# A change to a kernel

A Trainium2 kernel in Tile. Each change is traced through the code before it is run; then its result is given, and at the end why.

## The inputs

From the reference program:

~~~python
D_MODEL = 2048
BATCH = 1
SEQ = 512
DEPTH = 1
CHUNK = 64
N_MIXERS = 4
N_CONV_LAYERS = len(range(0, DEPTH, N_MIXERS))
N_POOL_LAYERS = len(range(1, DEPTH, N_MIXERS))
N_ATT_LAYERS = len(range(2, DEPTH, N_MIXERS))
N_SSM_LAYERS = len(range(3, DEPTH, N_MIXERS))
D_FF = 4 * D_MODEL
CONV_WIDTH = 3
POOL_WINDOWS = (2, 4, 8, 16)
N_POOL_GROUPS = len(POOL_WINDOWS)
POOL_GROUP = D_MODEL // N_POOL_GROUPS
ATT_HEAD_DIM = 128
ATT_HEADS = D_MODEL // ATT_HEAD_DIM
ATT_LEFT_CHUNKS = 8
ATT_PAD = ATT_LEFT_CHUNKS * CHUNK
ATT_BAND = ATT_PAD + CHUNK
REL_CLIP = 256
MASK_VALUE = -1e30
SSM_GROUP = 16
SSM_GROUPS = D_MODEL // SSM_GROUP
SSM_STATE = 64
SSM_BLOCK = 16
SSM_N_BLOCKS = SSM_GROUPS // SSM_BLOCK
DT_MIN = 1e-3
DT_MAX = 1e-1
RMS_EPS = 1e-6
kernel_name = 'interleaved_hybrid_streaming_encoder'
_drawn_inputs = setup_inputs
def setup_inputs(seed: int = 0) -> dict:
    key = jax.random.key(seed)
    ks = jax.random.split(key, 32)
    f32 = jnp.float32
    def nrm(k, shape, scale):
        return jax.random.normal(k, shape, f32) * scale
    nA, nB, nC, nD = N_CONV_LAYERS, N_POOL_LAYERS, N_ATT_LAYERS, N_SSM_LAYERS
    G, N = SSM_GROUPS, SSM_STATE
    inv_d = D_MODEL ** -0.5
    return {
        'x': nrm(ks[0], (BATCH, SEQ, D_MODEL), 1.0),
        'norm_mix': 1.0 + nrm(ks[1], (DEPTH, D_MODEL), 0.02),
        'norm_mlp': 1.0 + nrm(ks[2], (DEPTH, D_MODEL), 0.02),
        'mlp_w1': nrm(ks[3], (DEPTH, D_MODEL, D_FF), inv_d),
        'mlp_w2': nrm(ks[4], (DEPTH, D_FF, D_MODEL), D_FF ** -0.5),
        'conv_w_in': nrm(ks[5], (nA, D_MODEL, 3 * D_MODEL), inv_d),
        'conv_w': nrm(ks[6], (nA, CONV_WIDTH, D_MODEL), CONV_WIDTH ** -0.5),
        'conv_w_out': nrm(ks[7], (nA, D_MODEL, D_MODEL), inv_d),
        'pool_w_in': nrm(ks[8], (nB, D_MODEL, D_MODEL), inv_d),
        'pool_w_group': nrm(ks[9], (nB, N_POOL_GROUPS, POOL_GROUP, POOL_GROUP), POOL_GROUP ** -0.5),
        'pool_scale': 1.0 + nrm(ks[10], (nB, D_MODEL), 0.1),
        'att_w_qkv': nrm(ks[11], (nC, D_MODEL, 3 * D_MODEL), inv_d),
        'att_q_norm': 1.0 + nrm(ks[12], (nC, ATT_HEAD_DIM), 0.02),
        'att_k_norm': 1.0 + nrm(ks[13], (nC, ATT_HEAD_DIM), 0.02),
        'att_rel_bias': nrm(ks[14], (nC, ATT_HEADS, 2 * REL_CLIP + 1), 0.5),
        'att_w_out': nrm(ks[15], (nC, D_MODEL, D_MODEL), inv_d),
        'ssm_a_re': -0.5 + nrm(ks[16], (nD, G, N), 0.01),
        'ssm_a_im': math.pi * jnp.arange(N, dtype=f32) + nrm(ks[17], (nD, G, N), 0.01),
        'ssm_log_dt': jax.random.uniform(ks[18], (nD, G), f32, math.log(DT_MIN), math.log(DT_MAX)),
        'ssm_b_re': nrm(ks[19], (nD, G, N, SSM_GROUP), (2 * SSM_GROUP) ** -0.5),
        'ssm_b_im': nrm(ks[20], (nD, G, N, SSM_GROUP), (2 * SSM_GROUP) ** -0.5),
        'ssm_c_re': nrm(ks[21], (nD, G, SSM_GROUP, N), (2 * N) ** -0.5 * 4.0),
        'ssm_c_im': nrm(ks[22], (nD, G, SSM_GROUP, N), (2 * N) ** -0.5 * 4.0),
        'ssm_d': nrm(ks[23], (nD, D_MODEL), 1.0),
        'ssm_w_glu': nrm(ks[24], (nD, D_MODEL, 2 * D_MODEL), inv_d),
    }
def setup_inputs(seed=0):
    import zlib
    import numpy as np
    out = dict(_drawn_inputs(seed))
    spreads = {}
    factors = {'norm_mlp': 3.657}
    for name, (base, spread) in spreads.items():
        noise = np.random.default_rng([zlib.crc32(name.encode()), seed]).standard_normal(out[name].shape)
        drawn = base * np.exp(spread * noise) if base else spread * noise
        out[name] = __import__('jax').numpy.asarray(drawn.astype(out[name].dtype))
    for name, factor in factors.items():
        out[name] = (out[name] * factor).astype(out[name].dtype)
    return out
~~~

## The kernel

This version passes the check below.

~~~python
from contextlib import ExitStack
import concourse.bass as bass
import concourse.tile as tile
from concourse import mybir
from concourse.masks import make_identity
from concourse._compat import with_exitstack
F32 = mybir.dt.float32
F32R = mybir.dt.float32r
AF = mybir.ActivationFunctionType
ALU = mybir.AluOpType
P = 128
D = 2048
S = 512
DFF = 8192
KT = D // P
NP = KT // 2
HS = S // 2
GC = 256
XC = 512
NG = D // GC
NCH = DFF // D
QK = 4
WARM = 22
RING = 3
RMS_EPS = 1e-6
Y11, T1, T2, Y22, T3, Y21, T4 = range(7)
X11, S1, S2, S4, S3, X12, X22 = range(7)
@with_exitstack
def trunk_kernel(
    ctx: ExitStack,
    tc: tile.TileContext,
    x: bass.AP,
    norm_mix: bass.AP,
    norm_mlp: bass.AP,
    mlp_w1: bass.AP,
    mlp_w2: bass.AP,
    conv_w_in: bass.AP,
    conv_w: bass.AP,
    conv_w_out: bass.AP,
    out: bass.AP,
):
    nc = tc.nc
    x, out = x[0], out[0]
    w_in, w_out = conv_w_in[0], conv_w_out[0]
    w1, w2 = mlp_w1[0], mlp_w2[0]
    act, dve, pe = nc.scalar, nc.vector, nc.tensor
    dram = ctx.enter_context(tc.tile_pool(name="dram", bufs=1, space=bass.MemoryType.DRAM))
    cst = ctx.enter_context(tc.tile_pool(name="cst", bufs=1))
    wp = ctx.enter_context(tc.tile_pool(name="wp", bufs=2))
    psum = ctx.enter_context(tc.tile_pool(name="psum", bufs=8, space=bass.MemoryType.PSUM))
    x_res = dram.tile([NG, P, 2 * S], F32, name="x_res")
    x_mid = [dram.tile([NG, P, 2 * S], F32, name=f"x_mid{i}") for i in range(NCH)]
    t_mid = dram.tile([NP, P, 4, HS], F32, name="t_mid")
    hidden = [dram.tile([NP, P, 8, HS], F32, name=f"hidden{i}") for i in range(NCH)]
    cst.tile([P, 224], F32, name="lead")
    ident = cst.tile([P, P], F32, name="ident")
    ones = cst.tile([P, P], F32, name="ones")
    rows = cst.tile([5 * KT, P], F32, name="rows")
    par = cst.tile([P, P], F32, name="par")
    rbc = cst.tile([P, S], F32, name="rbc")
    ssq = cst.tile([P, S], F32, name="ssq")
    def gain(which, kt):
        return par[:, which * KT + kt : which * KT + kt + 1]
    def tap(i, kt):
        return par[:, (2 + i) * KT + kt : (2 + i) * KT + kt + 1]
    def split(hi, lo, src):
        act.copy(hi, src)
        dve.tensor_tensor(out=lo, in0=src, in1=hi.bitcast(F32), op=ALU.subtract)
    def bank():
        return psum.tile([P, S], F32, tag="acc", name="acc")
    def squares(xk, first, pool):
        if first:
            act.activation(ssq, xk, AF.Square)
        else:
            sq = pool.tile([P, S], F32, tag="sq", name="sq")
            act.activation(sq, xk, AF.Square)
            dve.tensor_tensor(out=ssq, in0=ssq, in1=sq, op=ALU.add)
    def token_factors(pool):
        total = bank()
        pe.matmul(total, ones, ssq, start=True, stop=True)
        m = pool.tile([P, S], F32, tag="sq", name="m")
        t = pool.tile([P, S], F32, tag="sq", name="t")
        dve.tensor_scalar(m, total, 1.0 / D, RMS_EPS, op0=ALU.mult, op1=ALU.add)
        act.activation(t, m, AF.Sqrt)
        dve.reciprocal(rbc, t)
        dve.tensor_tensor(out=t, in0=rbc, in1=rbc, op=ALU.mult)
        dve.tensor_tensor(out=t, in0=t, in1=m, op=ALU.mult)
        dve.tensor_scalar(t, t, -0.5, 1.5, op0=ALU.mult, op1=ALU.add)
        dve.tensor_tensor(out=rbc, in0=rbc, in1=t, op=ALU.mult)
    def load(w, r0, c0):
        r = wp.tile([P, KT, GC], F32, tag="r", name="r")
        for k in range(0, KT, QK):
            src = w[r0 + k * P : r0 + (k + QK) * P, c0 : c0 + GC]
            nc.sync.dma_start(r[:, k : k + QK, :], src.rearrange("(k p) c -> p k c", p=P))
        return r
    def operand(src, shape):
        hi = wp.tile(shape, F32R, tag="whi", name="whi", bufs=RING)
        lo = wp.tile(shape, F32R, tag="wlo", name="wlo", bufs=RING)
        split(hi, lo, src)
        return hi, lo
    def unit(acc, r, k0, a_hi, a_lo, k_first=False):
        hi, lo = operand(r[:, k0 : k0 + QK, :], [P, QK, GC])
        js, ks = range(2), range(QK)
        for j, k in [(j, k) for k in ks for j in js] if k_first else [(j, k) for j in js for k in ks]:
            cs = slice(j * P, (j + 1) * P)
            a, b = a_hi[:, k0 + k, :], a_lo[:, k0 + k, :]
            first, last = k0 + k == 0, k0 + k == KT - 1
            pe.matmul(acc[j], hi[:, k, cs], a, start=first, stop=False)
            pe.matmul(acc[j], hi[:, k, cs], b, start=False, stop=False)
            pe.matmul(acc[j], lo[:, k, cs], a, start=False, stop=last)
    def plain(w, c0, a_hi, a_lo):
        acc = [bank() for _ in range(2)]
        r = load(w, 0, c0)
        for k0 in range(0, KT, QK):
            unit(acc, r, k0, a_hi, a_lo)
        return acc
    def quarters(r):
        v = r.rearrange("p (k h) c -> p k h c", h=2)
        x11, x12, x21, x22 = v[:, :, 0, :P], v[:, :, 1, :P], v[:, :, 0, P:], v[:, :, 1, P:]
        shape = [P, NP, P]
        s_a = wp.tile(shape, F32, tag="s", name="s")
        s_b = wp.tile(shape, F32, tag="s", name="s")
        def tt(o, a, b, op=ALU.subtract):
            dve.tensor_tensor(out=o, in0=a, in1=b, op=op)
        tt(s_a, x21, x22, ALU.add)
        yield X11, operand(x11, shape)
        tt(s_b, s_a, x11)
        yield S1, operand(s_a, shape)
        yield S2, operand(s_b, shape)
        tt(s_a, x12, s_b)
        yield S4, operand(s_a, shape)
        tt(x21, x11, x21)
        yield S3, operand(x21, shape)
        yield X12, operand(x12, shape)
        yield X22, operand(x22, shape)
    def fast(r, forms, c):
        bx, by, bz = (bank()[:, :HS] for _ in range(3))
        sums = {X11: bx, S1: bz, S2: bx, S4: bz, S3: bx, X12: by, X22: bx}
        t0, t1 = slice(0, HS), slice(HS, S)
        for i, (hi, lo) in quarters(r):
            acc = sums[i]
            f_hi, f_lo = forms[i]
            for k in range(NP):
                first, last = k == 0 and i in (X11, S1, X12), k == NP - 1
                pe.matmul(acc, hi[:, k, :], f_hi[:, k, :], start=first, stop=False, skip_group_check=True)
                pe.matmul(acc, hi[:, k, :], f_lo[:, k, :], start=False, stop=False, skip_group_check=True)
                pe.matmul(acc, lo[:, k, :], f_hi[:, k, :], start=False, stop=last, skip_group_check=True)
            if i == X11:
                act.copy(c[:, 0, t0], acc)
            elif i == S1:
                act.copy(c[:, 1, t1], acc)
            elif i == S2:
                act.copy(c[:, 0, t1], acc)
            elif i == X22:
                act.copy(c[:, 1, t0], acc)
            else:
                o = {S4: c[:, 0, t1], S3: c[:, 1, t1], X12: c[:, 0, t0]}[i]
                dve.tensor_tensor(out=o, in0=acc, in1=o, op=ALU.add)
    def differences(q):
        for o, a, b in ((4, 1, 0), (5, 3, 4), (6, 3, 1), (7, 2, 5)):
            dve.tensor_tensor(out=q[:, o, :], in0=q[:, a, :], in1=q[:, b, :], op=ALU.subtract)
    PLACE = {Y11: 0, Y21: 2, Y22: 3, T1: 4, T2: 5, T3: 6, T4: 7}
    es_h = ExitStack()
    hp = es_h.enter_context(tc.tile_pool(name="hp", bufs=1))
    h_hi = hp.tile([P, KT, S], F32R, name="h_hi")
    h_lo = hp.tile([P, KT, S], F32R, name="h_lo")
    cw = es_h.enter_context(tc.tile_pool(name="cw", bufs=2))
    dve.memset(ones, 1.0)
    dve.memset(rows, 0.0)
    make_identity(nc, ident)
    act.dma_start(rows[:KT], norm_mix[0].rearrange("(k p) -> k p", p=P))
    act.dma_start(rows[KT : 2 * KT], norm_mlp[0].rearrange("(k p) -> k p", p=P))
    act.dma_start(rows[2 * KT :], conv_w[0].rearrange("t (k p) -> (t k) p", p=P))
    warm = bank()
    for _ in range(WARM):
        pe.matmul(warm[:, :P], ones, ones, start=True, stop=True)
    pc = bank()
    pe.transpose(pc[:, : 5 * KT], rows, ident[: 5 * KT, : 5 * KT])
    dve.tensor_copy(par[:, : 5 * KT], pc[:, : 5 * KT])
    parts = [D, 2 * D, 0]
    acc_n = [[bank() for _ in range(2)] for _ in range(2)]
    r_n = [wp.tile([P, KT, GC], F32, tag="r", name="r") for _ in range(2)]
    XK = XC // P
    with tc.tile_pool(name="xin", bufs=2, side="right", reuse_waits="tile") as xin:
        for c in range(D // XC):
            xn = xin.tile([P, S // P, XC], F32, tag="xn", name="xn")
            for b in range(S // P):
                nc.sync.dma_start(
                    xn[:, b, :], x[b * P : (b + 1) * P, c * XC : (c + 1) * XC]
                )
            for i in range(2):
                src = w_in[c * XC : (c + 1) * XC, parts[i] : parts[i] + GC]
                nc.sync.dma_start(
                    r_n[i][:, c * XK : (c + 1) * XK, :], src.rearrange("(k p) c -> p k c", p=P)
                )
            for j in range(0, XK, 2):
                xs = xin.tile([P, 2, S], F32, tag="xs", name="xs")
                for i in range(2):
                    kt = c * XK + j + i
                    pt = bank()
                    for b in range(S // P):
                        pe.transpose(
                            pt[:, b * P : (b + 1) * P], xn[:, b, (j + i) * P : (j + i + 1) * P], ident
                        )
                    act.activation(h_hi[:, kt, :], pt, AF.Copy, scale=gain(0, kt))
                    dve.scalar_tensor_tensor(
                        out=h_lo[:, kt, :], in0=pt, scalar=gain(0, kt),
                        in1=h_hi[:, kt, :].bitcast(F32), op0=ALU.mult, op1=ALU.subtract,
                    )
                    dve.tensor_copy(xs[:, i, :], pt)
                    squares(xs[:, i, :], kt == 0, cw)
                nc.sync.dma_start(x_res[(c * XK + j) // 2], xs.rearrange("p i t -> p (i t)"))
            for i in range(2):
                unit(acc_n[i], r_n[i], c * XK, h_hi, h_lo, k_first=c == 0)
        token_factors(cw)
    with tc.tile_pool(name="gp", bufs=1, side="right", reuse_waits="tile") as gp:
        g_hi = gp.tile([P, KT, S], F32R, name="g_hi")
        g_lo = gp.tile([P, KT, S], F32R, name="g_lo")
        pad = 16
        for n in range(NG):
            def part(i):
                if n == 0 and i < 2:
                    return acc_n[i]
                return plain(w_in, parts[i] + n * GC, h_hi, h_lo)
            acc_c = part(0)
            us = []
            for j in range(2):
                u = cw.tile([P, pad + S], F32, tag="u", name="u")
                dve.memset(u[:, pad - 2 : pad], 0.0)
                dve.tensor_tensor(out=u[:, pad:], in0=acc_c[j], in1=rbc, op=ALU.mult)
                us.append(u)
            acc_v = part(1)
            cvs = []
            for j in range(2):
                kt, u = n * 2 + j, us[j]
                cv = cw.tile([P, S], F32, tag="cv", name="cv")
                dve.tensor_tensor(out=cv, in0=acc_v[j], in1=rbc, op=ALU.mult)
                dve.tensor_tensor(out=u[:, pad:], in0=u[:, pad:], in1=cv, op=ALU.mult)
                act.activation(cv, u[:, pad - 2 : pad - 2 + S], AF.Copy, scale=tap(0, kt))
                for i in (1, 2):
                    dve.scalar_tensor_tensor(
                        out=cv, in0=u[:, pad - 2 + i : pad - 2 + i + S], scalar=tap(i, kt), in1=cv,
                        op0=ALU.mult, op1=ALU.add,
                    )
                dve.tensor_tensor(out=cv, in0=cv, in1=rbc, op=ALU.mult)
                cvs.append(cv)
            acc_b = part(2)
            for j in range(2):
                kt, cv = n * 2 + j, cvs[j]
                dve.tensor_tensor(out=cv, in0=acc_b[j], in1=cv, op=ALU.mult)
                split(g_hi[:, kt, :], g_lo[:, kt, :], cv)
        es_h.close()
        fa = ctx.enter_context(tc.tile_pool(name="fa", bufs=1, reuse_waits="tile"))
        def form(pool, i):
            return tuple(
                pool.tile([P, NP, HS], F32R, tag=f"f{n}{i}", name=f"f{n}") for n in ("hi", "lo")
            )
        forms = {i: form(fa, i) for i in (Y11, Y21, Y22)}
        with tc.tile_pool(name="ow", bufs=2, reuse_waits="tile") as ow:
            for n in range(NG):
                xt = ow.tile([P, 2, S], F32, tag="xt", name="xt")
                nc.sync.dma_start(xt.rearrange("p i t -> p (i t)"), x_res[n])
                acc = plain(w_out, n * GC, g_hi, g_lo)
                q = ow.tile([P, 8, HS], F32, tag="q", name="q")
                for j in range(2):
                    xk = xt[:, j, :]
                    dve.tensor_tensor(out=xk, in0=acc[j], in1=xk, op=ALU.add)
                    act.activation(
                        q[:, 2 * j : 2 * j + 2, :].rearrange("p h t -> p (h t)"), xk, AF.Copy,
                        scale=gain(1, 2 * n + j),
                    )
                nc.sync.dma_start(x_mid[0][n], xt.rearrange("p i t -> p (i t)"))
                for i in (Y11, Y21, Y22):
                    hi, lo = forms[i]
                    split(hi[:, n, :], lo[:, n, :], q[:, PLACE[i], :])
                differences(q)
                nc.sync.dma_start(t_mid[n], q[:, 4:, :])
                for j in range(2):
                    squares(xt[:, j, :], n + j == 0, ow)
    fb = ctx.enter_context(tc.tile_pool(name="fb", bufs=1, side="right", reuse_waits="tile"))
    home = {i: fa if i in (Y11, Y21, Y22) else fb for i in range(7)}
    def read(i, src, pool):
        f = pool.tile([P, NP, HS], F32, tag="q", name="f")
        nc.sync.dma_start(f, src.rearrange("k p t -> p k t"))
        made = form(home[i], i)
        split(*made, f)
        return made
    with tc.tile_pool(name="mw", bufs=2, reuse_waits="tile") as mw:
        for i, k in ((T1, 0), (T2, 1), (T3, 2), (T4, 3)):
            forms[i] = read(i, t_mid[:, :, k, :], mw)
        token_factors(mw)
        for n in range(DFF // GC):
            c = mw.tile([P, 2, S], F32, tag="c", name="c")
            fast(load(w1, 0, n * GC), forms, c)
            r = rbc.unsqueeze(1).to_broadcast([P, 2, S])
            dve.scalar_tensor_tensor(out=c, in0=c, scalar=0.0, in1=r, op0=ALU.max, op1=ALU.mult)
            q = mw.tile([P, 8, HS], F32, tag="q", name="q")
            act.activation(
                q[:, :4, :].rearrange("p q t -> p (q t)"), c.rearrange("p i t -> p (i t)"), AF.Square
            )
            differences(q)
            nc.sync.dma_start(hidden[n // NP][n % NP], q)
    with tc.tile_pool(name="vw", bufs=2, reuse_waits="tile") as vw:
        def finish(n, c):
            o = vw.tile([P, S // P, GC], F32, tag="o", name="o", bufs=1)
            for b in range(0, S // P, 2):
                pt = bank()
                for i in range(2):
                    for j in range(2):
                        pe.transpose(
                            pt[:, i * GC + j * P : i * GC + (j + 1) * P],
                            c[:, j, (b + i) * P : (b + i + 1) * P], ident,
                        )
                act.copy(o[:, b : b + 2, :].rearrange("p b c -> p (b c)"), pt)
            act.dma_start(out[:, n * GC : (n + 1) * GC].rearrange("(b p) c -> p b c", p=P), o)
        done = None
        for ch in range(NCH):
            for i in range(7):
                forms[i] = read(i, hidden[ch][:, :, PLACE[i], :], vw)
            for n in range(NG):
                xt = vw.tile([P, 2, S], F32, tag="xt", name="xt")
                nc.sync.dma_start(xt.rearrange("p i t -> p (i t)"), x_mid[ch][n])
                c = vw.tile([P, 2, S], F32, tag="c", name="c")
                fast(load(w2, ch * D, n * GC), forms, c)
                dve.tensor_tensor(out=c, in0=c, in1=xt, op=ALU.add)
                if ch < NCH - 1:
                    nc.sync.dma_start(x_mid[ch + 1][n], c.rearrange("p i t -> p (i t)"))
                else:
                    if done:
                        finish(*done)
                    done = n, c
        finish(*done)
_INS = [
    "x", "norm_mix", "norm_mlp", "mlp_w1", "mlp_w2", "conv_w_in", "conv_w", "conv_w_out",
]
_OUTS = [((1, S, D), "float32")]
def kernel(**inputs):
    import numpy as _np
    import concourse.bacc as _bacc
    import concourse.tile as _tile
    from concourse import mybir as _mybir
    from concourse.bass_utils import run_bass_kernel_spmd as _run
    nc = _bacc.Bacc("TRN2", target_bir_lowering=False, num_devices=1, dynamic_dma_scratch_size=1024)
    arrays, args = {}, []
    for name in _INS:
        a = _np.ascontiguousarray(inputs[name])
        arrays[f"in_{name}_dram"] = a
        args.append(nc.dram_tensor(f"in_{name}_dram", a.shape, _mybir.dt.from_np(a.dtype), kind="ExternalInput").ap())
    for i, (shape, dtype) in enumerate(_OUTS):
        dt = _mybir.dt.from_np(_np.dtype(dtype))
        args.append(nc.dram_tensor(f"out_{i}_dram", shape, dt, kind="ExternalOutput").ap())
    with _tile.TileContext(nc) as tc:
        trunk_kernel(tc, *args)
    r = _run(nc, [arrays], core_ids=[0])
    got = tuple(r.results[0][f"out_{i}_dram"] for i in range(len(_OUTS)))
    return got[0]
~~~

## The check

Each version is built for the chip and then run in the instruction-level simulator with its race detector on. The run must end, and the outputs must be finite and agree with the reference within bounds. A version can fail by a data race, a semaphore race, a deadlock, NaN or inf, wrong values, a read of memory that it has not written, or a refusal by the build. The simulator fills memory that was never written with NaN and refuses most reads of bytes that still belong to an earlier tile. Tile gives a tile its slot at its first write; tiles of one tag take their slots in the order in which the code first writes them, while other ready work may be reordered; a deadlock over slots is found when the kernel is built.

## Change 1, to the kernel above

~~~diff
--- before.py
+++ after.py
@@ -22,8 +22,11 @@
 QK = 4
 WARM = 22
 RING = 3
+LEAD = 2
 RMS_EPS = 1e-6
-Y11, T1, T2, Y22, T3, Y21, T4 = range(7)
+Y11, T1, T2, Y22, T3, Y21, T4, Y12 = range(8)
+PLACE = {Y11: 0, Y12: 1, Y21: 2, Y22: 3, T1: 4, T2: 5, T3: 6, T4: 7}
+HOME = {Y11: 0, Y12: 1, T1: 1, Y21: 2, Y22: 3}
 X11, S1, S2, S4, S3, X12, X22 = range(7)
 @with_exitstack
 def trunk_kernel(
@@ -50,15 +53,23 @@
     psum = ctx.enter_context(tc.tile_pool(name="psum", bufs=8, space=bass.MemoryType.PSUM))
     x_res = dram.tile([NG, P, 2 * S], F32, name="x_res")
     x_mid = [dram.tile([NG, P, 2 * S], F32, name=f"x_mid{i}") for i in range(NCH)]
-    t_mid = dram.tile([NP, P, 4, HS], F32, name="t_mid")
+    gated = dram.tile([NP, P, 8, HS], F32, name="gated")
+    normed = dram.tile([NP, P, 8, HS], F32, name="normed")
     hidden = [dram.tile([NP, P, 8, HS], F32, name=f"hidden{i}") for i in range(NCH)]
-    cst.tile([P, 224], F32, name="lead")
     ident = cst.tile([P, P], F32, name="ident")
     ones = cst.tile([P, P], F32, name="ones")
-    rows = cst.tile([5 * KT, P], F32, name="rows")
     par = cst.tile([P, P], F32, name="par")
     rbc = cst.tile([P, S], F32, name="rbc")
     ssq = cst.tile([P, S], F32, name="ssq")
+    cst.tile([P, 80], F32, name="ahead")
+    quart = [cst.tile([P, 4, NP, HS], F32R, name=f"q_{n}") for n in ("hi", "lo")]
+    sums = [cst.tile([P, 2, NP, HS], F32R, name=f"t_{n}") for n in ("hi", "lo")]
+    cst.tile([P, 16], F32, name="behind")
+    last_sum = [cst.tile([P, NP, HS], F32R, name=f"u_{n}") for n in ("hi", "lo")]
+    def form(i):
+        if i == T4:
+            return last_sum
+        return [quart[n][:, HOME[i]] if i in HOME else sums[n][:, i == T3] for n in range(2)]
     def gain(which, kt):
         return par[:, which * KT + kt : which * KT + kt + 1]
     def tap(i, kt):
@@ -68,18 +79,10 @@
         dve.tensor_tensor(out=lo, in0=src, in1=hi.bitcast(F32), op=ALU.subtract)
     def bank():
         return psum.tile([P, S], F32, tag="acc", name="acc")
-    def squares(xk, first, pool):
-        if first:
-            act.activation(ssq, xk, AF.Square)
-        else:
-            sq = pool.tile([P, S], F32, tag="sq", name="sq")
-            act.activation(sq, xk, AF.Square)
-            dve.tensor_tensor(out=ssq, in0=ssq, in1=sq, op=ALU.add)
-    def token_factors(pool):
+    def token_factors(tile):
         total = bank()
         pe.matmul(total, ones, ssq, start=True, stop=True)
-        m = pool.tile([P, S], F32, tag="sq", name="m")
-        t = pool.tile([P, S], F32, tag="sq", name="t")
+        m, t = tile("m"), tile("t")
         dve.tensor_scalar(m, total, 1.0 / D, RMS_EPS, op0=ALU.mult, op1=ALU.add)
         act.activation(t, m, AF.Sqrt)
         dve.reciprocal(rbc, t)
@@ -98,22 +101,17 @@
         lo = wp.tile(shape, F32R, tag="wlo", name="wlo", bufs=RING)
         split(hi, lo, src)
         return hi, lo
-    def unit(acc, r, k0, a_hi, a_lo, k_first=False):
-        hi, lo = operand(r[:, k0 : k0 + QK, :], [P, QK, GC])
+    def plain_operand(r, k0):
+        return operand(r[:, k0 : k0 + QK, :], [P, QK, GC])
+    def plain_products(acc, w, k0, k_first):
+        hi, lo = w
         js, ks = range(2), range(QK)
         for j, k in [(j, k) for k in ks for j in js] if k_first else [(j, k) for j in js for k in ks]:
-            cs = slice(j * P, (j + 1) * P)
-            a, b = a_hi[:, k0 + k, :], a_lo[:, k0 + k, :]
-            first, last = k0 + k == 0, k0 + k == KT - 1
-            pe.matmul(acc[j], hi[:, k, cs], a, start=first, stop=False)
+            cs, kt = slice(j * P, (j + 1) * P), k0 + k
+            a, b = (quart[i][:, kt % 2 * 2 : kt % 2 * 2 + 2, kt // 2, :] for i in range(2))
+            pe.matmul(acc[j], hi[:, k, cs], a, start=kt == 0, stop=False)
             pe.matmul(acc[j], hi[:, k, cs], b, start=False, stop=False)
-            pe.matmul(acc[j], lo[:, k, cs], a, start=False, stop=last)
-    def plain(w, c0, a_hi, a_lo):
-        acc = [bank() for _ in range(2)]
-        r = load(w, 0, c0)
-        for k0 in range(0, KT, QK):
-            unit(acc, r, k0, a_hi, a_lo)
-        return acc
+            pe.matmul(acc[j], lo[:, k, cs], a, start=False, stop=kt == KT - 1)
     def quarters(r):
         v = r.rearrange("p (k h) c -> p k h c", h=2)
         x11, x12, x21, x22 = v[:, :, 0, :P], v[:, :, 1, :P], v[:, :, 0, P:], v[:, :, 1, P:]
@@ -122,66 +120,247 @@
         s_b = wp.tile(shape, F32, tag="s", name="s")
         def tt(o, a, b, op=ALU.subtract):
             dve.tensor_tensor(out=o, in0=a, in1=b, op=op)
-        tt(s_a, x21, x22, ALU.add)
-        yield X11, operand(x11, shape)
-        tt(s_b, s_a, x11)
-        yield S1, operand(s_a, shape)
-        yield S2, operand(s_b, shape)
-        tt(s_a, x12, s_b)
-        yield S4, operand(s_a, shape)
-        tt(x21, x11, x21)
-        yield S3, operand(x21, shape)
-        yield X12, operand(x12, shape)
-        yield X22, operand(x22, shape)
-    def fast(r, forms, c):
-        bx, by, bz = (bank()[:, :HS] for _ in range(3))
-        sums = {X11: bx, S1: bz, S2: bx, S4: bz, S3: bx, X12: by, X22: bx}
+        add = {
+            S1: lambda: tt(s_a, x21, x22, ALU.add),
+            S2: lambda: tt(s_b, s_a, x11),
+            S4: lambda: tt(s_a, x12, s_b),
+            S3: lambda: tt(x21, x11, x21),
+        }
+        src = {X11: x11, S1: s_a, S2: s_b, S4: s_a, S3: x21, X12: x12, X22: x22}
+        return add, {i: lambda t=t: operand(t, shape) for i, t in src.items()}
+    def differences(q):
+        def tt(o, a, b):
+            dve.tensor_tensor(out=q[:, o, :], in0=q[:, a, :], in1=q[:, b, :], op=ALU.subtract)
+        tt(slice(4, 8, 2), slice(1, 4, 2), slice(0, 2))
+        tt(5, 3, 4)
+        tt(7, 2, 5)
+    steps = []
+    between = {}
+    def at(i, fn, *args):
+        between.setdefault(i, []).append((fn, args))
+    loads = []
+    def new_block(w, r0, c0, n):
+        box = {"start": len(steps), "end": len(steps) + n}
+        at(loads[-2]["end"] - LEAD - 1 if len(loads) > 1 else -1, lambda: box.update(r=load(w, r0, c0)))
+        loads.append(box)
+        return box
+    def tile_c(box):
+        box["c"] = mw.tile([P, 2, S], F32, tag="c", name="c")
+        return box["c"]
+    def plain(w, r0, c0):
+        box = new_block(w, r0, c0, KT // QK)
+        def multiply(op, k0):
+            if k0 == 0:
+                box["acc"] = [bank() for _ in range(2)]
+            plain_products(box["acc"], op, k0, k_first=True)
+        def out(k0):
+            if k0 == KT - QK:
+                c = tile_c(box)
+                for j in range(2):
+                    act.copy(c[:, j, :], box["acc"][j])
+        for k0 in range(0, KT, QK):
+            steps.append((
+                lambda: None,
+                lambda k0=k0: plain_operand(box["r"], k0),
+                lambda op, k0=k0: multiply(op, k0),
+                lambda k0=k0: out(k0),
+            ))
+        return box
+    def fast(w, r0, c0, late=False):
+        box = new_block(w, r0, c0, 7)
         t0, t1 = slice(0, HS), slice(HS, S)
-        for i, (hi, lo) in quarters(r):
-            acc = sums[i]
-            f_hi, f_lo = forms[i]
+        def add(i):
+            if "made" not in box:
+                box["made"] = quarters(box["r"])
+            box["made"][0].get(i, lambda: None)()
+        def multiply(op, i):
+            if i == X11:
+                bx, by, bz = (bank()[:, :HS] for _ in range(3))
+                box["acc"] = {X11: bx, S1: bz, S2: bx, S4: bz, S3: bx, X12: by, X22: bx}
+            acc = box["acc"][i]
+            hi, lo = op
+            f_hi, f_lo = form(i)
             for k in range(NP):
                 first, last = k == 0 and i in (X11, S1, X12), k == NP - 1
                 pe.matmul(acc, hi[:, k, :], f_hi[:, k, :], start=first, stop=False, skip_group_check=True)
                 pe.matmul(acc, hi[:, k, :], f_lo[:, k, :], start=False, stop=False, skip_group_check=True)
                 pe.matmul(acc, lo[:, k, :], f_hi[:, k, :], start=False, stop=last, skip_group_check=True)
-            if i == X11:
-                act.copy(c[:, 0, t0], acc)
-            elif i == S1:
-                act.copy(c[:, 1, t1], acc)
-            elif i == S2:
-                act.copy(c[:, 0, t1], acc)
-            elif i == X22:
-                act.copy(c[:, 1, t0], acc)
+        def out(i):
+            acc = box["acc"][i]
+            c = tile_c(box) if i == X11 else box["c"]
+            o = {
+                X11: c[:, 0, t0], S1: c[:, 1, t1], S2: c[:, 0, t1], S4: c[:, 0, t1],
+                S3: c[:, 1, t1], X12: c[:, 0, t0], X22: c[:, 1, t0],
+            }[i]
+            if i in (S4, S3, X12):
+                dve.tensor_tensor(out=o, in0=acc, in1=o, op=ALU.add)
             else:
-                o = {S4: c[:, 0, t1], S3: c[:, 1, t1], X12: c[:, 0, t0]}[i]
-                dve.tensor_tensor(out=o, in0=acc, in1=o, op=ALU.add)
-    def differences(q):
-        for o, a, b in ((4, 1, 0), (5, 3, 4), (6, 3, 1), (7, 2, 5)):
-            dve.tensor_tensor(out=q[:, o, :], in0=q[:, a, :], in1=q[:, b, :], op=ALU.subtract)
-    PLACE = {Y11: 0, Y21: 2, Y22: 3, T1: 4, T2: 5, T3: 6, T4: 7}
-    es_h = ExitStack()
-    hp = es_h.enter_context(tc.tile_pool(name="hp", bufs=1))
-    h_hi = hp.tile([P, KT, S], F32R, name="h_hi")
-    h_lo = hp.tile([P, KT, S], F32R, name="h_lo")
-    cw = es_h.enter_context(tc.tile_pool(name="cw", bufs=2))
-    dve.memset(ones, 1.0)
-    dve.memset(rows, 0.0)
-    make_identity(nc, ident)
-    act.dma_start(rows[:KT], norm_mix[0].rearrange("(k p) -> k p", p=P))
-    act.dma_start(rows[KT : 2 * KT], norm_mlp[0].rearrange("(k p) -> k p", p=P))
-    act.dma_start(rows[2 * KT :], conv_w[0].rearrange("t (k p) -> (t k) p", p=P))
-    warm = bank()
-    for _ in range(WARM):
-        pe.matmul(warm[:, :P], ones, ones, start=True, stop=True)
-    pc = bank()
-    pe.transpose(pc[:, : 5 * KT], rows, ident[: 5 * KT, : 5 * KT])
-    dve.tensor_copy(par[:, : 5 * KT], pc[:, : 5 * KT])
+                act.copy(o, acc)
+        for i in (X11, X12, S1, S2, S4, S3, X22) if late else range(7):
+            steps.append((
+                lambda i=i: add(i),
+                lambda i=i: box["made"][1][i](),
+                lambda op, i=i: multiply(op, i),
+                lambda i=i: out(i),
+            ))
+        return box
+    def tile_q(name):
+        return mw.tile([P, 8, HS], F32, tag="q", name=name, bufs=3)
+    def tile_x(name="xt"):
+        return mw.tile([P, 2, 16 + S], F32, tag="xt", name=name)
+    def fetch(box, src, i):
+        box[i] = tile_q("f")
+        nc.sync.dma_start(box[i], src[:, :, PLACE[i], :].rearrange("k p t -> p k t"))
+    def settle(box, i):
+        split(*form(i), box.pop(i))
+    def fetch_pairs(box, src, k, n):
+        box[k] = tile_q("f")
+        for i in range(n):
+            nc.sync.dma_start(box[k][:, 4 * i : 4 * i + 4, :], src[k + i, :, :4, :])
+    def settle_pairs(box, k, n):
+        f = box.pop(k).rearrange("p (k q) t -> p q k t", q=4)[:, :, :n, :]
+        split(*(quart[i][:, :, k : k + n, :] for i in range(2)), f)
+    def settle_last(box):
+        split(*(quart[i][:, :, NP - 1, :] for i in range(2)), box["q"][:, :4, :])
+    def pass_over(last, first, src):
+        s, f, box = last["start"], first["start"], {}
+        at(s - 2, fetch_pairs, box, src, 0, 2)
+        at(s, fetch_pairs, box, src, 2, 2)
+        at(s + 1, settle_pairs, box, 0, 2)
+        at(s + 1, fetch_pairs, box, src, 4, 2)
+        at(s + 2, settle_pairs, box, 2, 2)
+        at(s + 3, settle_pairs, box, 4, 2)
+        at(s + 3, fetch_pairs, box, src, 6, 1)
+        at(f, settle_pairs, box, 6, 1)
+        at(f, settle_last, last)
+        box = {}
+        at(f + 1, fetch, box, src, T2)
+        at(f + 2, fetch, box, src, T3)
+        at(f + 3, settle, box, T2)
+        at(f + 3, fetch, box, src, T1)
+        at(f + 3, settle, box, T3)
+        at(f + 3, fetch, box, src, T4)
+        at(f + 4, settle, box, T1)
+        at(f + 6, settle, box, T4)
+    def exchange(start, src, reads):
+        box = {}
+        for i in range(7):
+            at(start + reads[i], fetch, box, src, i)
+        for i, t in enumerate((2, 3, 4, 6, 9, 10, 11)):
+            at(start + t, settle, box, i)
+    wide = lambda t: t.unsqueeze(1).to_broadcast([P, 2, S])
+    flat = lambda t: t.rearrange("p i t -> p (i t)")
+    def tt(o, a, b, op):
+        dve.tensor_tensor(out=o, in0=a, in1=b, op=op)
+    def keep(box, dst):
+        nc.sync.dma_start(dst, box["q"])
+    def conv(n, box_c, box_v, d):
+        e = box_v["end"]
+        def product():
+            u = box_v["u"] = tile_x("u")
+            dve.memset(u[:, :, 14:16], 0.0)
+            tt(box_v["c"], box_c["c"], box_v["c"], ALU.mult)
+            tt(u[:, :, 16:], box_v["c"], wide(ssq), ALU.mult)
+        def taps():
+            u = box_v["u"]
+            cv = box_v["cv"] = tile_x("cv")[:, :, :S]
+            for j in range(2):
+                act.activation(cv[:, j, :], u[:, j, 14 : 14 + S], AF.Copy, scale=tap(0, 2 * n + j))
+                for i in (1, 2):
+                    dve.scalar_tensor_tensor(
+                        out=cv[:, j, :], in0=u[:, j, 14 + i : 14 + i + S], scalar=tap(i, 2 * n + j),
+                        in1=cv[:, j, :], op0=ALU.mult, op1=ALU.add,
+                    )
+        at(e + d, product)
+        at(e + d + 1, taps)
+    def gate(n, box_v, box, d):
+        def product():
+            q = box["q"] = tile_q("q")
+            tt(box["c"], box["c"], box_v["cv"], ALU.mult)
+            tt(q[:, :4, :].rearrange("p (i h) t -> p i (h t)", h=2), box["c"], wide(rbc), ALU.mult)
+        at(box["end"] + d, product)
+        at(box["end"] + d, lambda: differences(box["q"]))
+        at(box["end"] + d + 1, keep, box, gated[n])
+    def residual(n, box, d):
+        def fetch_x():
+            box["x"] = tile_x()[:, :, :S]
+            nc.sync.dma_start(box["x"], x_res[n].rearrange("p (i t) -> p i t", i=2))
+        def product():
+            q, xt = tile_q("q"), box["x"]
+            box["q"] = q
+            tt(xt, box["c"], xt, ALU.add)
+            for j in range(2):
+                act.activation(
+                    q[:, 2 * j : 2 * j + 2, :].rearrange("p h t -> p (h t)"), xt[:, j, :], AF.Copy,
+                    scale=gain(1, 2 * n + j),
+                )
+            differences(q)
+        def rest():
+            xt, c = box["x"], box["c"]
+            nc.sync.dma_start(x_mid[0][n].rearrange("p (i t) -> p i t", i=2), xt)
+            act.activation(c, xt, AF.Square)
+            for j in range(2):
+                if n + j == 0:
+                    tt(ssq, c[:, 0, :], c[:, 1, :], ALU.add)
+                elif n:
+                    tt(ssq, ssq, c[:, j, :], ALU.add)
+        at(box["start"] + 1, fetch_x)
+        at(box["end"] + d, product)
+        at(box["end"] + d + 1, keep, box, normed[n])
+        at(box["end"] + d + 1, rest)
+    def squared_relu(n, box):
+        def product():
+            c = box["c"]
+            q = box["q"] = tile_q("q")
+            dve.scalar_tensor_tensor(out=c, in0=c, scalar=0.0, in1=wide(rbc), op0=ALU.max, op1=ALU.mult)
+            act.activation(q[:, :4, :].rearrange("p q t -> p (q t)"), flat(c), AF.Square)
+        at(box["end"] + 2, product)
+        at(box["end"] + 3, lambda: differences(box["q"]))
+        at(box["end"] + 4, keep, box, hidden[n // NP][n % NP])
+    def add_up(ch, n, box):
+        def fetch_x():
+            box["x"] = tile_x()[:, :, :S]
+            nc.sync.dma_start(box["x"], x_mid[ch][n].rearrange("p (i t) -> p i t", i=2))
+        def product():
+            tt(box["c"], box["c"], box["x"], ALU.add)
+        def finish():
+            c = box["c"]
+            o = tile_q("o").rearrange("p a t -> p (a t)")[:, : S // P * GC]
+            o = o.rearrange("p (b c) -> p b c", b=S // P)
+            for b in range(0, S // P, 2):
+                pt = bank()
+                for i in range(2):
+                    for j in range(2):
+                        pe.transpose(
+                            pt[:, i * GC + j * P : i * GC + (j + 1) * P],
+                            c[:, j, (b + i) * P : (b + i + 1) * P], ident,
+                        )
+                act.copy(o[:, b : b + 2, :].rearrange("p b c -> p (b c)"), pt)
+            nc.sync.dma_start(out[:, n * GC : (n + 1) * GC].rearrange("(b p) c -> p b c", p=P), o)
+        at(box["start"] + 2, fetch_x)
+        at(box["end"] + 2, product)
+        if ch < NCH - 1:
+            at(box["end"] + 3, lambda: nc.sync.dma_start(x_mid[ch + 1][n], flat(box["c"])))
+        else:
+            at(box["end"] + 4, finish)
     parts = [D, 2 * D, 0]
-    acc_n = [[bank() for _ in range(2)] for _ in range(2)]
-    r_n = [wp.tile([P, KT, GC], F32, tag="r", name="r") for _ in range(2)]
-    XK = XC // P
-    with tc.tile_pool(name="xin", bufs=2, side="right", reuse_waits="tile") as xin:
+    with tc.tile_pool(name="xin", bufs=2) as xin:
+        rows = xin.tile([5 * KT, P], F32, name="rows", bufs=1)
+        dve.memset(ones, 1.0)
+        dve.memset(rows, 0.0)
+        make_identity(nc, ident)
+        act.dma_start(rows[:KT], norm_mix[0].rearrange("(k p) -> k p", p=P))
+        act.dma_start(rows[KT : 2 * KT], norm_mlp[0].rearrange("(k p) -> k p", p=P))
+        act.dma_start(rows[2 * KT :], conv_w[0].rearrange("t (k p) -> (t k) p", p=P))
+        warm = bank()
+        for _ in range(WARM):
+            pe.matmul(warm[:, :P], ones, ones, start=True, stop=True)
+        pc = bank()
+        pe.transpose(pc[:, : 5 * KT], rows, ident[: 5 * KT, : 5 * KT])
+        dve.tensor_copy(par[:, : 5 * KT], pc[:, : 5 * KT])
+        acc_n = [[bank() for _ in range(2)] for _ in range(2)]
+        r_n = [wp.tile([P, KT, GC], F32, tag="r", name="r") for _ in range(2)]
+        XK = XC // P
         for c in range(D // XC):
             xn = xin.tile([P, S // P, XC], F32, tag="xn", name="xn")
             for b in range(S // P):
@@ -202,134 +381,124 @@
                         pe.transpose(
                             pt[:, b * P : (b + 1) * P], xn[:, b, (j + i) * P : (j + i + 1) * P], ident
                         )
-                    act.activation(h_hi[:, kt, :], pt, AF.Copy, scale=gain(0, kt))
+                    hi, lo = (quart[n][:, 2 * i : 2 * i + 2, kt // 2, :] for n in range(2))
+                    pt = pt.rearrange("p (h t) -> p h t", h=2)
+                    act.activation(hi, pt, AF.Copy, scale=gain(0, kt))
                     dve.scalar_tensor_tensor(
-                        out=h_lo[:, kt, :], in0=pt, scalar=gain(0, kt),
-                        in1=h_hi[:, kt, :].bitcast(F32), op0=ALU.mult, op1=ALU.subtract,
+                        out=lo, in0=pt, scalar=gain(0, kt), in1=hi.bitcast(F32),
+                        op0=ALU.mult, op1=ALU.subtract,
                     )
-                    dve.tensor_copy(xs[:, i, :], pt)
-                    squares(xs[:, i, :], kt == 0, cw)
-                nc.sync.dma_start(x_res[(c * XK + j) // 2], xs.rearrange("p i t -> p (i t)"))
+                    dve.tensor_copy(xs[:, i, :].rearrange("p (h t) -> p h t", h=2), pt)
+                    if kt == 0:
+                        act.activation(ssq, xs[:, i, :], AF.Square)
+                    else:
+                        sq = xin.tile([P, S], F32, tag="sq", name="sq")
+                        act.activation(sq, xs[:, i, :], AF.Square)
+                        tt(ssq, ssq, sq, ALU.add)
+                nc.sync.dma_start(x_res[(c * XK + j) // 2], flat(xs))
             for i in range(2):
-                unit(acc_n[i], r_n[i], c * XK, h_hi, h_lo, k_first=c == 0)
-        token_factors(cw)
-    with tc.tile_pool(name="gp", bufs=1, side="right", reuse_waits="tile") as gp:
-        g_hi = gp.tile([P, KT, S], F32R, name="g_hi")
-        g_lo = gp.tile([P, KT, S], F32R, name="g_lo")
-        pad = 16
+                plain_products(acc_n[i], plain_operand(r_n[i], c * XK), c * XK, k_first=c == 0)
+        token_factors(lambda name: xin.tile([P, S], F32, tag="sq", name=name))
+        tt(ssq, rbc, rbc, ALU.mult)
+    mw = ctx.enter_context(tc.tile_pool(name="mw", bufs=2, reuse_waits="tile"))
+    def early():
+        for i in range(2):
+            c = tile_c(boxes[i])
+            for j in range(2):
+                act.copy(c[:, j, :], acc_n[i][j])
+    def normed_quarter(box, i):
+        for k in range(NP):
+            act.activation(box[i][:, k, :], box[i][:, k, :], AF.Copy, scale=gain(0, 2 * k + (i in (Y21, Y22))))
+    boxes = [{"end": 0}, {"end": 0}]
+    at(0, early)
+    trios = []
+    for n in range(NG):
+        trio = []
+        for i in range(3):
+            if n == 0 and i < 2:
+                trio.append(boxes[i])
+            elif (n, i) in ((0, 2), (1, 0), (NG - 1, 2)):
+                trio.append(plain(w_in, 0, parts[i] + n * GC))
+            else:
+                trio.append(fast(w_in, 0, parts[i] + n * GC, late=(n, i) == (1, 1)))
+            if i == 1:
+                conv(n, *trio, 0 if n in (0, NG - 1) else 2)
+        gate(n, *trio[1:], 0 if n in (0, NG - 1) else 2)
+    in_last = trio[2]
+    x_q = x_res.rearrange("n p (q t) -> n p q t", q=4)
+    hb = {}
+    def fetch_h(i):
+        hb[i] = tile_q("f")
+        nc.sync.dma_start(hb[i], x_q[:, :, PLACE[i], :].rearrange("k p t -> p k t"))
+    def difference(o, a, b):
+        tt(hb[o], hb[a], hb[b], ALU.subtract)
+    def settle_h(i, o):
+        split(*form(o), hb.pop(i))
+    at(0, fetch_h, Y12)
+    at(0, fetch_h, Y11)
+    at(1, normed_quarter, hb, Y12)
+    at(1, normed_quarter, hb, Y11)
+    at(1, fetch_h, Y22)
+    at(2, difference, Y11, Y12, Y11)
+    at(2, normed_quarter, hb, Y22)
+    at(3, difference, Y12, Y22, Y12)
+    at(3, settle_h, Y12, T3)
+    at(4, difference, Y22, Y22, Y11)
+    at(5, fetch_h, Y21)
+    at(5, lambda: split(*form(T2), hb[Y22]))
+    at(7, normed_quarter, hb, Y21)
+    at(8, settle_h, Y11, T1)
+    at(9, difference, Y21, Y21, Y22)
+    at(10, settle_h, Y21, T4)
+    at(in_last["start"] - 9, fetch_h, Y12)
+    at(in_last["start"] - 6, normed_quarter, hb, Y12)
+    at(in_last["start"] - 4, settle_h, Y12, Y12)
+    for n in range(NG):
+        if n in (0, NG - 1):
+            box = plain(w_out, 0, n * GC)
+        else:
+            box = fast(w_out, 0, n * GC, late=n == 1)
+        if n == 0:
+            pass_over(in_last, box, gated)
+        if n == NG - 1:
+            back = {}
+            at(box["start"] - 8, fetch, back, gated, Y12)
+            at(box["start"] - 4, settle, back, Y12)
+        residual(n, box, 0 if n >= NG - 2 else 2)
+    for n in range(DFF // GC):
+        last, box = box, fast(w1, 0, n * GC, late=n == 1) if n else plain(w1, 0, n * GC)
+        if n == 0:
+            pass_over(last, box, normed)
+            at(box["start"] + 2, token_factors, lambda name: tile_x(name)[:, 0, :S])
+        if n == DFF // GC - 1:
+            exchange(box["start"], hidden[0], (-2, -1, 2, 3, 4, 5, 6))
+        squared_relu(n, box)
+    for ch in range(NCH):
+        if ch:
+            exchange(box["start"], hidden[ch], (-2, -1, 0, 2, 3, 4, 6))
         for n in range(NG):
-            def part(i):
-                if n == 0 and i < 2:
-                    return acc_n[i]
-                return plain(w_in, parts[i] + n * GC, h_hi, h_lo)
-            acc_c = part(0)
-            us = []
-            for j in range(2):
-                u = cw.tile([P, pad + S], F32, tag="u", name="u")
-                dve.memset(u[:, pad - 2 : pad], 0.0)
-                dve.tensor_tensor(out=u[:, pad:], in0=acc_c[j], in1=rbc, op=ALU.mult)
-                us.append(u)
-            acc_v = part(1)
-            cvs = []
-            for j in range(2):
-                kt, u = n * 2 + j, us[j]
-                cv = cw.tile([P, S], F32, tag="cv", name="cv")
-                dve.tensor_tensor(out=cv, in0=acc_v[j], in1=rbc, op=ALU.mult)
-                dve.tensor_tensor(out=u[:, pad:], in0=u[:, pad:], in1=cv, op=ALU.mult)
-                act.activation(cv, u[:, pad - 2 : pad - 2 + S], AF.Copy, scale=tap(0, kt))
-                for i in (1, 2):
-                    dve.scalar_tensor_tensor(
-                        out=cv, in0=u[:, pad - 2 + i : pad - 2 + i + S], scalar=tap(i, kt), in1=cv,
-                        op0=ALU.mult, op1=ALU.add,
-                    )
-                dve.tensor_tensor(out=cv, in0=cv, in1=rbc, op=ALU.mult)
-                cvs.append(cv)
-            acc_b = part(2)
-            for j in range(2):
-                kt, cv = n * 2 + j, cvs[j]
-                dve.tensor_tensor(out=cv, in0=acc_b[j], in1=cv, op=ALU.mult)
-                split(g_hi[:, kt, :], g_lo[:, kt, :], cv)
-        es_h.close()
-        fa = ctx.enter_context(tc.tile_pool(name="fa", bufs=1, reuse_waits="tile"))
-        def form(pool, i):
-            return tuple(
-                pool.tile([P, NP, HS], F32R, tag=f"f{n}{i}", name=f"f{n}") for n in ("hi", "lo")
-            )
-        forms = {i: form(fa, i) for i in (Y11, Y21, Y22)}
-        with tc.tile_pool(name="ow", bufs=2, reuse_waits="tile") as ow:
-            for n in range(NG):
-                xt = ow.tile([P, 2, S], F32, tag="xt", name="xt")
-                nc.sync.dma_start(xt.rearrange("p i t -> p (i t)"), x_res[n])
-                acc = plain(w_out, n * GC, g_hi, g_lo)
-                q = ow.tile([P, 8, HS], F32, tag="q", name="q")
-                for j in range(2):
-                    xk = xt[:, j, :]
-                    dve.tensor_tensor(out=xk, in0=acc[j], in1=xk, op=ALU.add)
-                    act.activation(
-                        q[:, 2 * j : 2 * j + 2, :].rearrange("p h t -> p (h t)"), xk, AF.Copy,
-                        scale=gain(1, 2 * n + j),
-                    )
-                nc.sync.dma_start(x_mid[0][n], xt.rearrange("p i t -> p (i t)"))
-                for i in (Y11, Y21, Y22):
-                    hi, lo = forms[i]
-                    split(hi[:, n, :], lo[:, n, :], q[:, PLACE[i], :])
-                differences(q)
-                nc.sync.dma_start(t_mid[n], q[:, 4:, :])
-                for j in range(2):
-                    squares(xt[:, j, :], n + j == 0, ow)
-    fb = ctx.enter_context(tc.tile_pool(name="fb", bufs=1, side="right", reuse_waits="tile"))
-    home = {i: fa if i in (Y11, Y21, Y22) else fb for i in range(7)}
-    def read(i, src, pool):
-        f = pool.tile([P, NP, HS], F32, tag="q", name="f")
-        nc.sync.dma_start(f, src.rearrange("k p t -> p k t"))
-        made = form(home[i], i)
-        split(*made, f)
-        return made
-    with tc.tile_pool(name="mw", bufs=2, reuse_waits="tile") as mw:
-        for i, k in ((T1, 0), (T2, 1), (T3, 2), (T4, 3)):
-            forms[i] = read(i, t_mid[:, :, k, :], mw)
-        token_factors(mw)
-        for n in range(DFF // GC):
-            c = mw.tile([P, 2, S], F32, tag="c", name="c")
-            fast(load(w1, 0, n * GC), forms, c)
-            r = rbc.unsqueeze(1).to_broadcast([P, 2, S])
-            dve.scalar_tensor_tensor(out=c, in0=c, scalar=0.0, in1=r, op0=ALU.max, op1=ALU.mult)
-            q = mw.tile([P, 8, HS], F32, tag="q", name="q")
-            act.activation(
-                q[:, :4, :].rearrange("p q t -> p (q t)"), c.rearrange("p i t -> p (i t)"), AF.Square
-            )
-            differences(q)
-            nc.sync.dma_start(hidden[n // NP][n % NP], q)
-    with tc.tile_pool(name="vw", bufs=2, reuse_waits="tile") as vw:
-        def finish(n, c):
-            o = vw.tile([P, S // P, GC], F32, tag="o", name="o", bufs=1)
-            for b in range(0, S // P, 2):
-                pt = bank()
-                for i in range(2):
-                    for j in range(2):
-                        pe.transpose(
-                            pt[:, i * GC + j * P : i * GC + (j + 1) * P],
-                            c[:, j, (b + i) * P : (b + i + 1) * P], ident,
-                        )
-                act.copy(o[:, b : b + 2, :].rearrange("p b c -> p (b c)"), pt)
-            act.dma_start(out[:, n * GC : (n + 1) * GC].rearrange("(b p) c -> p b c", p=P), o)
-        done = None
-        for ch in range(NCH):
-            for i in range(7):
-                forms[i] = read(i, hidden[ch][:, :, PLACE[i], :], vw)
-            for n in range(NG):
-                xt = vw.tile([P, 2, S], F32, tag="xt", name="xt")
-                nc.sync.dma_start(xt.rearrange("p i t -> p (i t)"), x_mid[ch][n])
-                c = vw.tile([P, 2, S], F32, tag="c", name="c")
-                fast(load(w2, ch * D, n * GC), forms, c)
-                dve.tensor_tensor(out=c, in0=c, in1=xt, op=ALU.add)
-                if ch < NCH - 1:
-                    nc.sync.dma_start(x_mid[ch + 1][n], c.rearrange("p i t -> p (i t)"))
-                else:
-                    if done:
-                        finish(*done)
-                    done = n, c
-        finish(*done)
+            box = fast(w2, ch * D, n * GC)
+            add_up(ch, n, box)
+    def extra(i):
+        for fn, args in between.get(i, ()):
+            fn(*args)
+    with tc.manual_schedule():
+        extra(-1)
+        made = []
+        for i in range(-LEAD - 1, len(steps)):
+            if i >= 0:
+                steps[i][2](made.pop(0))
+            if i >= 1:
+                steps[i - 1][3]()
+            if i + LEAD + 1 < len(steps):
+                steps[i + LEAD + 1][0]()
+            if 0 <= i + LEAD < len(steps):
+                made.append(steps[i + LEAD][1]())
+            if i >= 0:
+                extra(i)
+        steps[-1][3]()
+        for i in range(len(steps), max(between) + 1):
+            extra(i)
 _INS = [
     "x", "norm_mix", "norm_mlp", "mlp_w1", "mlp_w2", "conv_w_in", "conv_w", "conv_w_out",
 ]
~~~

### Trace

1. Hunks in order.
- Constants: `LEAD = 2`, `Y12` as an eighth id, `PLACE` and `HOME`.
- DRAM: `t_mid` becomes `gated` and `normed`. SBUF: `quart`, `sums`, `last_sum` in `cst`, with `form(i)` to index them.
- `token_factors` takes a tile maker; `unit` splits into `plain_operand` and `plain_products`.
- `quarters` returns closures. `differences` is three instructions.
- `steps`, `between`, `loads` hold a software pipeline. `plain` adds 4 steps, `fast` adds 7.
- Helpers `conv`, `gate`, `residual`, `squared_relu`, `add_up`, `pass_over`, `exchange` schedule work with `at`.
- Input phase: writes `quart`, and `ssq` becomes rbc squared. Pool `mw` (bufs=2) has tags `c`, `xt`, `q` (bufs=3).
- The final loop runs under `tc.manual_schedule()`.

2. Space, per partition in bytes. `cst`: 3*512 + 2*2048 + 320 + 65536 + 32768 + 64 + 16384 = 120704. `wp`: r 32768, whi and wlo 24576, s 8192, giving 65536. `mw`: c 8192, xt 2*4224 = 8448, q 24576, giving 41216. Sum 227456. The limit is a little under 229376 less the 1024 scratch given in `dynamic_dma_scratch_size`, so about 228,200. It fits, with about 700 bytes left. `xin` (16384 + 8192 + 4096 + 512) is smaller than `mw`.

3. Step numbers. (n=0, part 2) plain: 0..3. n=1: plain 4..7, late fast 8..14, fast 15..21. n=2: 22..42. The last trio is 127..133, 134..140, plain 141..144. w_out n=0 is 145..148, n=6 is 184..190, n=7 is 191..194. w1 n=0 is 195..198.

4. Trip i runs multiply(i), out(i-1), add(i+3), operand(i+2), extra(i). Is an operand ready for every pop? Trip -2 makes operand 0, trip -1 makes operand 1, and trip 0 pops 0 and makes 2. At most three are live, which is `RING = 3`. The loads of blocks 0 and 1 come at `extra(-1)`. Block 2 loads at extra(4-3=1), after operand 3 is made in trip 1, and is first read by add at trip 5. The `r` ring holds.

5. Does rewriting `s_a` destroy S1's operand? With start s in the normal order, S1's operand is made at trip s-1 and S4's add runs at trip s. S2's add at s-1 reads `s_a` before that. `x21` is overwritten at s+1, after S1's add at s-2. In the late order S1 is at position 2 and S4 at 4, the same distance. Sound.

6. PSUM groups. X11, S2, S3, X22 share bx, S1 and S4 share bz, X12 has by. Starts are on X11, S1, X12 in both orders. Each bank tile is its own bank, so `start` clears no neighbour's bits.

7. Forms of h. Plain reads `quart[:, 0:2]` for even kt and `2:4` for odd kt, as the input phase writes them. T1 shares slot 1 with Y12. Its settle is at extra(8), after the last plain multiply 7 and before S1 at step 10. T2 is settled at 5, T3 at 3, T4 at 10, before use at 11, 13 and 14. Names: after `difference(Y11, Y12, Y11)`, hb[Y11] is T1, then Y12 becomes Y22-Y12 = T3, Y22 becomes T2, and Y21 becomes T4. This matches `differences`.

8. Return of Y12 before plain blocks. It is settled at 141-4 = 137, while block 134 used T1 at 135. For w_out n=7 it is settled at 187, while block 184 used T1 at 185. Both close.

9. Tag `q`, three slots. At 4: hb[Y11], hb[Y22] and the gate's q. At 5 `keep` frees q before `fetch_h` of Y21. Around 141..151 the fetches and settles alternate, and the gate's q at 145 meets only the tile of k=6. No fourth tile is needed there.

10. Tag `c`, two slots (`tile_c` has no bufs override, the pool says 2). For n=0, `early` writes two at extra(0) and `product` at extra(0) reads both. The third `c` is written at trip 4. Good.

11. n=1, with A = 4..7, B = 8..14, C = 15..21. A's `c` is written by out(7) at trip 8. B's first write is out(8) at trip 9, and its last output is out(14) at trip 15. `conv` gets d=2, since n is neither 0 nor 7. So `tt(box_v["c"], box_c["c"], box_v["c"], ALU.mult)`, the last read of A's tile, runs at extra(15+2 = 17). B's tile is read there too. C's `c` is made by `c = tile_c(box) if i == X11`, in out(15) at trip 16, and first written there by `act.copy`. Is either slot free at trip 16? No: both tiles have readers one trip later.

12. Could the product overtake? The copy at trip 16 sits on ScalarE ahead of the hi copy of operand 18 in the same trip. DVE's `lo` subtract for operand 18 reads that hi, and stands before the product of trip 17 on the same engine. The Trainium skill (TensorE and PSUM pages) gives ScalarE and VectorE as strict FIFO. So the ScalarE copy waits for the release, the release waits for the DVE product, that waits behind the DVE `lo`, and the `lo` waits for the hi behind the copy. In traced order this is a cycle. Only moving the product ahead would open it. The block is `tc.manual_schedule()`, whose body is not printed; its name and the hand-laid order point to traced order.

13. Middle trip, n=2: B is 29..35, `product` at 38, C's first write at 37. The same cycle repeats. Last, n=7: d=0, product at 141, C plain writes at 145. Good. So the fault needs d=2 with a fast C, which is n=1 to 6. No room exists for a third `c`, as step 2 leaves about 700 bytes.

14. Tag `c` elsewhere. `gate` at C.end+2 reads C's tile; the next block writes at end+1 and the one after at end+8, so two are live. `add_up` and `squared_relu` behave likewise. `finish` at end+4 also precedes end+8.

15. Tag `xt`. u comes at 17, cv at 18, and cv is read by the gate at 24. Residual: x at start+1, `rest` at end+3, two live. `token_factors` at 197 takes two, with the last `rest` at 196, so `ssq` is complete.

16. Index legality: `sums[n][:, i == T3]` indexes with a bool; the Trainium skill does not say, and a Python bool is an int. `gated[n]` is written by `keep` before the fetches of its last row: keep at 146 stands before the T2 fetch at 146 in registration order.

17. Weighing. Forms, operands, PSUM groups, DRAM order and space all close. The `c` tag does not: three tiles must live at trip 16 over two slots, with the release behind the third's first write on strict queues. The build would be expected to report this slot deadlock. The doubt is whether the scheduler may still move the product ahead; then the version would likely pass.

Verdict before the run: it deadlocks (chance of passing: 30 in 100).

### Result

The version deadlocked.

~~~text
DeadlockException: Deadlock detected!
Tile r_1318 (needed by I-1319, InstDMACopy from kernel.py::97) is waiting for a slot of tag 'r' (without tag= or offset=, a tile's tag is its name) of pool 'wp' (bufs=2); all of that tag's slots are held by r_1089, r_854.
Tile c_1211 (needed by I-1212, InstTensorCopy from kernel.py::198) is waiting for a slot of tag 'c' (without tag= or offset=, a tile's tag is its name) of pool 'mw' (bufs=2); all of that tag's slots are held by c_955, c_989.
If the tiles on a line above must be live at the same time, raise bufs= for their tag or give some of them another tag.
  line 521, in kernel: with _tile.TileContext(nc) as tc:
~~~

## Trying a fix

Steps 11 and 12 found it. c_1211 is likely block C's tile at n=1, behind A's and B's, c_955 and c_989. r_1318 is a consequence: r_1089 and r_854 await operands stuck behind that copy. The product must precede C's first write; d=0 does this without space.

~~~diff
--- before.py
+++ after.py
@@ -423,5 +423,5 @@
                 trio.append(fast(w_in, 0, parts[i] + n * GC, late=(n, i) == (1, 1)))
             if i == 1:
-                conv(n, *trio, 0 if n in (0, NG - 1) else 2)
+                conv(n, *trio, 0)
         gate(n, *trio[1:], 0 if n in (0, NG - 1) else 2)
     in_last = trio[2]
~~~

With d=0 the product at n=1 is traced in trip 15, after B's last output and before C's first write in trip 16; n=2 to 6 follow alike. Both c slots are then free for C and the next A. u and cv still need two xt slots, and no space is added. In exchange some q fetches precede the settles that free their slots, but on different engines. Numerical bounds or a hidden race remain the doubt. Chance of passing: 80 in 100.

The patched version gave wrong values.

~~~text
output 0 (1, 512, 2048): relative error 3.194e-01 (under 2e-2 is asked for); farthest at (0, 490, 997): 37.841251373291016 for -2.435059070587158
~~~

### A second try, on top of the first

The deadlock is gone; the run now shows a second fault that it hid: relative error 3.194e-01. With `late`, steps go `X11, X12, S1, S2, S4, S3, X22`. S3 and X22 both accumulate in `bx`, and trip i runs multiply(i) before out(i-1). At n=1 of the first projection, S3 is step 13 and X22 step 14: trip 14 adds X22's product into `bx` before `out(S3)` adds `bx` to `c[:, 1, t1]`. The same happens at n=1 of `w_out` and `w1`, and later layers spread it. A repair must put another bank between S3 and X22. Step 6's check of starts missed this. X12 cannot stand second as well without S2's sum preceding S1's, so the order becomes `range(7)`.

~~~diff
--- before.py
+++ after.py
@@ -197,5 +197,5 @@
             else:
                 act.copy(o, acc)
-        for i in (X11, X12, S1, S2, S4, S3, X22) if late else range(7):
+        for i in range(7):
             steps.append((
                 lambda i=i: add(i),
~~~

In this order every two uses of `bx` have a step on another bank between them, so each output reads its own partial sum; `bz` has S2 between S1 and S4. The new risk is forms used earlier. T1 is settled at extra(8) and read at step 9; after a pass it is settled at 149 or 199 and read at 150 or 200. T2, T3 and T4 stay ahead too. A further hidden value fault is the remaining doubt. Chance of passing: 86 in 100.

The patched version passed the check.

The pass confirms that S3's output must read `bx` before X22 adds to it. Together the edits cure both faults in the check; no chip was used. They give up conv's two-trip delay for n=1 to 6 and the late order at three blocks; `late` is now idle. "cannot stand second as well without S2's sum preceding S1's" is false: S2's step would come first, but S1's sum could still be made before it. "A repair must put another bank between S3 and X22" is too strict: laying S3's output ahead of X22's products would also do.

## Why change 1 failed

In a hand-laid order, the first write that needs a slot must not hold up, through its engine's queue or through data that waits on it, the last read that frees the slot. The message and the printed trip loop show this rule broken. Laying the read first is the safe way, but it is not always needed: in the passing version's `exchange`, some fetches are laid ahead of the settles that free their slots, and there the fetch waits on the sync queue while the settle runs on ScalarE and VectorE. Before the change the projection products were read straight from PSUM, and each `c` tile's last reader came before the block that needed its slot.

The second rule concerns a partial sum: its read must be laid ahead of the next matmul that accumulates into the same elements. A later read waits for that matmul too and gets the larger sum. The Trainium skill (PSUM page) allows a synchronised read in the middle of a group. With outputs one trip behind products, two successive steps may not accumulate into the same elements if the first step's sum is read. The old `fast` loop laid each output before the next product, so two successive steps on one bank were safe there.

On a chip. The build stops while the instructions are being ordered, so no program exists and nothing reaches a chip.

The trace in hindsight. The forecast of a deadlock was right, and for the right cause. Steps 11 and 12 decided it.

Step 6 checked where the groups start but not when their partial sums are read, so step 17 is false where it says that the PSUM groups close. The wrong values after the first try show it.

Step 4 is false where it says block 2 "is first read by add at trip 5". X11's add is the empty `lambda: None`, so the first read of the data comes at trip 6. The verdict does not change.

The open doubt was whether the scheduler might move the product ahead. Step 12 rested there on the name `manual_schedule`, whose body is not printed. The result settles it: the product was not moved. Step 12's "Only moving the product ahead would open it" is too strict: moving the hi copies of operands 18 and 19 ahead of C's copies on ScalarE would open that cycle too. The failing build stopped before it could show step 13's later trips, n=2 to 6; the patched version builds through them with d = 0.

To carry over. When work is delayed by whole trips in a hand-ordered software pipeline, list for each tag the trip of every first write and every last read. Where a first write needs a slot whose last read is laid later in the order, the build can deadlock. List for each accumulating bank, too, the trip of every partial read and of the next product into the same elements: a read laid after that product takes a wrong sum.
